# A change to a kernel

A Trainium2 kernel in raw Bass. Each change is traced through the code before it is run; then its result is given, and at the end why.

## The inputs

From the reference program:

~~~python
D_MODEL = 1024
BATCH = 1
SEQ = 256
DEPTH = 2
DA_HEADS = 4
DA_HEAD_DIM = 64
DA_QK_WIDTH = DA_HEADS * 2 * DA_HEAD_DIM
DA_WIDTH = DA_HEADS * 2 * DA_HEAD_DIM
MLA_HEADS = 8
MLA_Q_RANK = 256
MLA_KV_RANK = 128
MLA_NOPE = 64
MLA_ROPE = 32
MLA_V = 64
MLA_QK = MLA_NOPE + MLA_ROPE
MLA_WIDTH = MLA_HEADS * MLA_V
SSM_D_INNER = D_MODEL
SSM_HEAD_DIM = 64
SSM_HEADS = SSM_D_INNER // SSM_HEAD_DIM
SSM_GROUPS = 4
SSM_STATE = 128
SSM_CONV = 4
SSM_CHUNK = 128
SSM_CONV_DIM = SSM_D_INNER + 2 * SSM_GROUPS * SSM_STATE
FFN_DIM = 2816
FFN_CONV = 3
REL_BUCKETS = 32
REL_MAX_DIST = 128
ROPE_THETA = 10000.0
Q_BLOCK = 128
EPS = 1e-6
_IN_SIZES = (DA_QK_WIDTH, DA_QK_WIDTH, DA_WIDTH, MLA_Q_RANK, MLA_KV_RANK, MLA_ROPE,
             SSM_D_INNER, SSM_CONV_DIM, SSM_HEADS, 3 * D_MODEL)
IN_COLS = sum(_IN_SIZES)
_IN_OFFSETS = tuple(int(v) for v in np.cumsum(_IN_SIZES)[:-1])
f32 = jnp.float32
DEPTH_2 = 1
HEAD_DIM = 64
MIX_WIDTH = D_MODEL
A_WIDTH = A_HEADS * HEAD_DIM
def setup_inputs(seed=0):
    out = dict(first_inputs(seed))
    for name, value in second_inputs(seed + 1).items():
        if name != "x":
            out[name + "_2"] = value
    return out
def setup_inputs(seed=0):
    import zlib
    import numpy as np
    out = dict(_drawn_inputs(seed))
    spreads = {}
    factors = {'norm_mix': 3.187,
     'da_q_norm': 8.0,
     'da_k_norm': 5.042,
     'da_subln': 3.604,
     'mla_q_a_norm': 6.997,
     'mla_kv_a_norm': 5.219,
     'mla_q_norm': 5.474,
     'mla_k_norm': 8.0,
     'ssm_conv_b': 3.344,
     'ssm_norm': 2.969,
     'q_norm_g_2': 7.758,
     'k_norm_g_2': 4.533,
     'out_norm_a_g_2': 25.531,
     'out_norm_b_g_2': 25.237,
     'router_group_b_2': 33.344,
     'router_expert_b_2': 51.016,
     'final_norm_g_2': 7.548,
     'norm2_g_2': 8.0}
    for name, (base, spread) in spreads.items():
        noise = np.random.default_rng([zlib.crc32(name.encode()), seed]).standard_normal(out[name].shape)
        drawn = base * np.exp(spread * noise) if base else spread * noise
        out[name] = __import__('jax').numpy.asarray(drawn.astype(out[name].dtype))
    for name, factor in factors.items():
        out[name] = (out[name] * factor).astype(out[name].dtype)
    return out
~~~

## The kernel

This version passes the check below. Parts that the changes do not touch are left out, as marked.

~~~python
from contextlib import ExitStack
import numpy as np
import concourse.bass as bass
from concourse import mybir
F32 = mybir.dt.float32
I32 = mybir.dt.int32
ALU = mybir.AluOpType
ACT = mybir.ActivationFunctionType
AX = mybir.AxisListType.X
P = 128
D = 1024
SEQ = 256
T = SEQ // P
KT = D // P
DEPTH = 2
# ... lines 16 to 18 left out
ML_H, ML_N, ML_R, ML_V = 8, 64, 32, 64
ML_QK = ML_N + ML_R
# ... lines 21 to 143 left out
PAIR_CHUNKS = 3 * AT_ONCE
# ... lines 145 to 148 left out
UNITS = 6 * DEPTH
# ... lines 150 to 186 left out
def program(nc, a, consts, put_rows, out):
    ctx = ExitStack()
    with ctx:
        def sb(name, shape, dt=F32):
            return ctx.enter_context(nc.sbuf_tensor(name, [P] + shape, dt))[:]
        def sem(name):
            return ctx.enter_context(nc.semaphore(name))
        def bc(ap, axis, n):
            ap = ap.unsqueeze(axis)
            shape = list(ap.shape)
            shape[axis] = n
            return ap.to_broadcast(shape)
        def shaped(ap, *shape):
            if len(shape) == 1:
                return ap
            names = "abcd"[:len(shape)]
            return ap.rearrange(f"p ({' '.join(names)}) -> p {' '.join(names)}", **dict(zip(names, shape)))
# ... lines 204 to 231 left out
        yT = sb("yT", [8, SEQ])
        ysT = sb("ysT", [8, SEQ])
        kv = shaped(ysT.rearrange("p a b -> p (a b)"), T, 1024)
# ... lines 235 to 237 left out
        S = view(0, 1024)
        PT = view(1024, 8, P)
# ... lines 240 to 253 left out
        sqk = shaped(yT[:, 0:4].rearrange("p k n -> p (k n)"), T, ML_H, ML_N)
# ... lines 255 to 278 left out
        steps = [yT[:, 4 * i:4 * i + 4, :].rearrange("p h n -> p (h n)") for i in range(2)] + [view(2048 + 1024 * i, 1024) for i in range(6)]
# ... lines 280 to 301 left out
        PT2 = [shaped(yT[:, 4 * i:4 * i + 4, :].rearrange("p h n -> p (h n)"), 8, P) for i in range(2)]
# ... lines 303 to 313 left out
        xg = shaped(yT.rearrange("p h n -> p (h n)"), 2, KT, P)
# ... lines 315 to 320 left out
        sqx3 = shaped(yT.rearrange("p k n -> p (k n)"), T, D)
# ... lines 322 to 336 left out
        psums = sb("psums", [8])
        rps = sb("rps", [8])
# ... lines 339 to 351 left out
        csb = sb("csb", [T, SM_H])
        ecs = sb("ecs", [T, SM_H])
        acc = [ctx.enter_context(nc.psum_tensor(f"acc{b}", [P, 1024], F32))[:] for b in range(2)]
        aux = ctx.enter_context(nc.psum_tensor("aux", [P, 1024], F32))[:]
        aux2 = ctx.enter_context(nc.psum_tensor("aux2", [P, 512], F32))[:]
        pmod = ctx.enter_context(nc.psum_tensor("pmod", [P, 512], F32))[:]
        three_banks = [aux[:, 0:512], aux[:, 512:1024], aux2]
        ident = kc[:, K_ID:K_ID + P]
        tri = kc[:, K_TRI:K_TRI + P]
        landed = [sem(f"landed{s}") for s in range(SLOTS)]
        acc_full = [sem(f"acc_full{b}") for b in range(2)]
        acc_free = [sem(f"acc_free{b}") for b in range(2)]
        dn_done, dn_pair = sem("dn_done"), sem("dn_pair")
        part_ready = sem("part_ready")
        ada_done = sem("ada_done")
        x_in, places_in, vectors_in, rows_in, kc_in = (sem(n) for n in ("x_in", "places_in", "vectors_in", "rows_in", "kc_in"))
        step_ready, bias_full, bias_out, bias_put, bias_in = (sem(n) for n in ("step_ready", "bias_full", "bias_out", "bias_put", "bias_in"))
        early_full, early_out = sem("early_full"), sem("early_out")
        fill = sem("fill")
        c_silu, c_ready, c_in, c_wide, rope_ang, rope_done = sem("c_silu"), sem("c_ready"), sem("c_in"), sem("c_wide"), sem("rope_ang"), sem("rope_done")
        x_sq, x_ss, x_rt, h_scaled, h_ready = (sem(n) for n in ("x_sq", "x_ss", "x_rt", "h_scaled", "h_ready"))
        x_new = sem("x_new")
        al_exp, lam_arg, lam_exp = (sem(n) for n in ("al_exp", "lam_arg", "lam_exp"))
        qk_ss, qk_rt, qk_n = (sem(n) for n in ("qk_ss", "qk_rt", "qk_n"))
        qkT, qkT_out = sem("qkT"), sem("qkT_out")
# ... lines 377 to 386 stand in the diff
        dasel_ready, csT_full, csm_ready, r_full, seg_ready, seg_exp, m_ready, y_full, y_out = (
            sem(n) for n in ("dasel_ready", "csT_full", "csm_ready", "r_full", "seg_ready", "seg_exp", "m_ready", "y_full", "y_out"))
        st_full, st_out, yo_full, yo_out = (sem(n) for n in ("st_full", "st_out", "yo_full", "yo_out"))
        y_gated, y_rt, y_n, ysT_t, ysT_out, ysT_late = (sem(n) for n in ("y_gated", "y_rt", "y_n", "ysT_t", "ysT_out", "ysT_late"))
        merged_b, merged = sem("merged_b"), sem("merged")
        u_tap, u_silu, act_ready = (sem(n) for n in ("u_tap", "u_silu", "act_ready"))
        late_in, a2_n, b2_n, t2, t2_out = (sem(n) for n in ("late_in", "a2_n", "b2_n", "t2", "t2_out"))
        a2_ss, a2_rt = sem("a2_ss"), sem("a2_rt")
        on_full, on_rt, on_n, oT_t, oT_out = (sem(n) for n in ("on_full", "on_rt", "on_n", "oT_t", "oT_out"))
        h2_t, h2_out, lg_full, lg_sub, lg_exp, top_sub, top_exp = (
            sem(n) for n in ("h2_t", "h2_out", "lg_full", "lg_sub", "lg_exp", "top_sub", "top_exp"))
        og_ready, pos_full, routed = sem("og_ready"), sem("pos_full"), sem("routed")
        pm_ready, gx_full, gx_out, pt_full, pt_out = (sem(n) for n in ("pm_ready", "gx_full", "gx_out", "pt_full", "pt_out"))
        spent, g_silu, he_ready, he_t, he_out = (sem(n) for n in ("spent", "g_silu", "he_ready", "he_t", "he_out"))
        expert_in = [sem(f"expert_in{s}") if n is None else landed[n] for s, n in enumerate(RING_OF)]
        part_full, part_out, fold_full = sem("part_full"), sem("part_out"), sem("fold_full")
        yg_out, sc_full, x_added = sem("yg_out"), sem("sc_full"), sem("x_added")
        tok_t, tok_out, x_last, fin_ready, stored = (sem(n) for n in ("tok_t", "tok_out", "x_last", "fin_ready", "stored"))
        shaped_kv = lambda ap: ap.rearrange("p t (h n) -> p t h n", h=ML_H)
        block = ctx.enter_context(nc.Block())
        def release_of(l, name):
            if name.startswith("dn"):
                return dn_done, 6 * l + 6 + int(name[2:]) + 1
            if name.startswith("ada"):
                return part_ready, 12 * l + ADA_AHEAD + ADA_ORDER.index(int(name[3:])) + 1
# ... lines 412 to 414 left out
        def layer_source(name, l):
            def rows_of(w, c0, c1, r0=0, r1=D):
                n = (r1 - r0) // P
                return w[l:l + 1, r0:r1, c0:c1].rearrange("l (k p) n -> p (l k) n", p=P), n * (c1 - c0), n
# ... lines 419 to 447 left out
        def _(sp):
# ... lines 449 to 492 left out
            for i, name in enumerate(MID_CHUNKS):
# ... lines 494 to 498 left out
                w, c0, c1 = {"m_qa": ("w_in_2", 0, 512), "m_kva": ("w_in_2", 512, 768), "m_qb": ("w_in_2", 768, 1280),
                             "m_kb": ("w_in_2", 1280, 1792), "m_vb": ("w_in_2", 1792, 2304),
                             "m_wo0": ("w_out_2", 0, 512), "m_wo1": ("w_out_2", 512, 1024)}[name]
                sp.dma_start(shaped(ring[:, s, 0:KT * (c1 - c0)], KT, c1 - c0),
                             a[w].rearrange("l (k p) n -> p (l k) n", p=P)[:, :, c0:c1]).then_inc(landed[s], 16)
# ... lines 504 to 534 left out
        def _(pe):
            def transposes(ins_outs, signal):
                for src, dst in ins_outs:
                    n = src.shape[0]
                    last = pe.transpose(dst, src, ident[0:n, 0:n])
                last.then_inc(signal, 1)
            pe.wait_ge(fill, 1)
            def norm_sum(before, squared=sqx):
                for k in range(KT):
                    if k % 2 == 0:
                        pe.wait_ge(x_sq, 2 * before + k // 2 + 1)
                    mm = pe.matmul(aux2[:, 0:SEQ], ones, squared[:, k, :], start=(k == 0), stop=(k == KT - 1))
# ... lines 547 to 575 left out
            for l in range(DEPTH):
# ... lines 577 to 583 left out
                def feature_piece(use, j, w, c0, x, fresh=None):
                    n = w.shape[1]
                    for k in range(n):
                        if fresh is not None:
                            pe.wait_ge(h_ready, fresh + k + 1)
                        mm = pe.matmul(acc[LU.buf[use]][:, SEQ * j:SEQ * j + SEQ], w[:, k, c0:c0 + P], x[:, k, :],
# ... lines 590 to 616 left out
                for n in range(4):
                    i, h0 = n // 2, 2 * (n % 2)
                    if n == 3:
                        pe.wait_ge(qkT_out, 4 * l + 1)
                    transposes([(qk[:, i, t, P * (h0 + h):P * (h0 + h) + P], three_banks[n % 3][:, SEQ * h + P * t:SEQ * h + P * t + P])
# ... lines 622 to 643 left out
                def ml_unit(n):
                    return [(0, 0, 8, 1), (1, 0, 4, 2), (1, 4, 4, 2)][n]
                def da_scores(n):
                    t, h0, nh, nk = da_unit(n)
                    for i in range(nh):
                        for m in range(2):
                            mm = pe.matmul(aux[:, 512 * m + P * nk * i:512 * m + P * nk * (i + 1)],
                                           qTa[64 * m:64 * m + 64, h0 + i, P * t:P * t + P],
                                           kTa[64 * m:64 * m + 64, h0 + i, 0:P * nk], start=True, stop=True)
                    mm.then_inc(s_full, 1)
                def ml_scores(n):
                    t, h0, nh, nk = ml_unit(n)
                    for i in range(nh):
                        mm = pe.matmul(aux[:, P * nk * i:P * nk * (i + 1)], qTm[0:ML_QK, h0 + i, P * t:P * t + P],
                                       kTm[0:ML_QK, h0 + i, 0:P * nk], start=True, stop=True)
                    mm.then_inc(s_full, 1)
                def prob_transposes(count):
                    transposes([(S[:, P * i:P * i + P], aux[:, P * i:P * i + P]) for i in range(count)], t_full)
                def values(n, unit, width, v):
                    t, h0, nh, nk = unit
                    pe.wait_ge(t_out, l * 6 + n + 1)
                    if n:
                        pe.wait_ge(o_out, l * 6 + n)
                    for i in range(nh):
                        for k in range(nk):
                            mm = pe.matmul(aux2[:, width * i:width * i + width], PT[:, i * nk + k, :], v(h0 + i, k),
                                           start=(k == 0), stop=(k == nk - 1))
                    mm.then_inc(o_full, 1)
# ... lines 672 to 678 stand in the diff
                gate_pieces("gb1", 0, 3)
                pe.wait_ge(oa_n, l + 1)
                transposes([(o[:, t, P * j:P * j + P], aux[:, SEQ * j + P * t:SEQ * j + P * t + P])
                            for j in range(4) for t in range(T)], yaT_t)
                gate_pieces("gb1", 3, 4)
                pe.wait_ge(yaT_out, l + 1)
                pe.wait_ge(m_n, l + 1)
                for i in range(8):
                    if i >= 3:
                        pe.wait_ge(mT_out, 8 * l + i - 2)
# ... lines 689 to 695 stand in the diff
                    for u in range(2):
                        if n < 2:
                            if u == 0:
                                open_acc(f"z{n}")
                            token_piece(f"z{n}", u, 512 * u, w, hT)
                        else:
                            open_acc(f"ba{u}")
# ... lines 703 to 719 stand in the diff
                gate_pieces("xbc3", 0, 4)
                pe.wait_ge(xs_out, 2 * l + 1)
                xs_transposes(1)
                pe.wait_ge(xb_ready, 4 * l + 3)
# ... lines 724 to 729 stand in the diff
                    for g in range(SM_G):
                        mm = pe.matmul(aux2[:, P * g:P * g + P], xb[:, 8 + g, P * t:P * t + P],
                                       xb[:, 12 + g, P * t:P * t + P], start=True, stop=True)
                    mm.then_inc(cb_full, 1)
                def decays(hc):
                    pe.wait_ge(csm_ready, 4 * l + hc + 1)
                    for g in range(2):
                        pe.matmul(aux[:, 512 * g:512 * g + 512], ones[64 * g:64 * g + 64, :],
                                  csm[64 * g:64 * g + 64].rearrange("p h n -> p (h n)"), start=True, stop=True).then_inc(r_full, 1)
                def diagonal(hc):
                    t, h0 = hc // 2, 8 * (hc % 2)
                    pe.wait_ge(m_ready, 4 * l + hc + 1)
                    if hc == 0 or hc == 2:
                        pe.wait_ge(cb_out, 2 * l + t + 1)
                    else:
                        pe.wait_ge(y_out, 4 * l + hc)
                    for h in range(8):
                        mm = pe.matmul(aux2[:, SM_D * h:SM_D * h + SM_D], E[:, h, :],
                                       xdt[:, t, SM_D * (h0 + h):SM_D * (h0 + h + 1)], start=True, stop=True)
                    mm.then_inc(y_full, 1)
                pe.wait_ge(dasel_ready, l + 1)
                for hc in range(4):
                    mm = pe.matmul(pmod[:, P * hc:P * hc + P], dasel[:, hc, :], tri, start=True, stop=True)
                mm.then_inc(csT_full, 1)
# ... lines 754 to 759 left out
                for j in range(4):
                    feature_piece("bb1", j, w, 512 + P * j, yT[:, 4:8, :])
# ... lines 762 to 789 left out
                transposes([(y[:, 1, P * k:P * k + P], aux2[:, P * k:P * k + P]) for k in range(4)], ysT_t)
# ... lines 791 to 893 left out
            for u in range(8):
                pe.wait_ge(p_exp, UNITS + u + 1)
                if u:
                    pe.wait_ge(t_out, UNITS + 2 * u)
                for m in range(2):
                    transposes([(S2[u % 2][:, P * i:P * i + P], aux[:, P * i:P * i + P]) for i in range(4 * m, 4 * m + 4)], t_full)
# ... lines 900 to 905 left out
                if u:
                    pe.wait_ge(o_out, UNITS + u)
                for m in range(2):
                    pe.wait_ge(t_out, UNITS + 2 * u + m + 1)
                    for i in range(2):
                        head = 4 * (u % 2) + 2 * i + m
                        for k in range(T):
                            v = va2[:, k, D2 * (head // 4):D2 * (head // 4 + 1)] if u < 4 else vb2[:, k, D2 * head:D2 * head + D2]
                            mm = pe.matmul(aux2[:, D2 * (2 * i + m):D2 * (2 * i + m + 1)], PT2[u % 2][:, 2 * (2 * m + i) + k, :], v,
                                           start=(k == 0), stop=(k == T - 1))
                mm.then_inc(o_full, 1)
# ... lines 917 to 963 left out
            def hidden(c0, b, dst):
                for e in range(AT_ONCE):
                    static_in(c0 + e)
                for k in range(KT):
                    for e in range(AT_ONCE):
                        w = shaped(slots8[(c0 + e) % W_SLOTS], KT, DE)
# ... lines 970 to 992 left out
            def turn():
                transposes([(he[:, P * j:P * j + P], aux2[:, P * j:P * j + P]) for j in range(4)], he_t)
            def down(c0):
                for e in range(AT_ONCE):
                    static_in(c0 + e)
                for k in range(4):
                    for n in range(2):
                        for e in range(AT_ONCE):
                            w = shaped(slots8[(c0 + e) % W_SLOTS], 4, D)
# ... lines 1002 to 1017 left out
            for q in range(PAIRS):
                b, c0 = q % 2, PAIR_CHUNKS * q
                pe.wait_ge(gx_out, q + 1)
                hidden(c0, b, acc[b][:, 0:512])
# ... lines 1022 to 1026 left out
                hidden(c0 + AT_ONCE, b, acc[b][:, 512:1024])
# ... lines 1028 to 1040 left out
                down(c0 + 2 * AT_ONCE)
# ... lines 1042 to 1071 left out
        def _(act_):
            act = act_
            copy = lambda dst, src: act.activation(dst, src, ACT.Copy)
# ... lines 1075 to 1089 left out
            root(rstd, aux2[:, 0:SEQ], D, (x_rt, 1))
            for g in range(STEP_GROUPS):
                act.wait_ge(bias_full, 2 * g + 2)
                copy(bias1[:, g, :] if g < 4 else bias0[:, g - 4, :], acc[1][:, 512 * (g % 2):512 * (g % 2) + 512]).then_inc(bias_out, 1)
            act.drain().then_inc(acc_free[1], 1)
            for l in range(DEPTH):
# ... lines 1096 to 1112 left out
                def exps(n, blocks):
                    act.wait_ge(s_max, l * 6 + n + 1)
                    for i, s in enumerate(blocks):
                        last = act.activation(s, s, ACT.Exp, bias=nmx[:, i:i + 1], accum_out=psums[:, i:i + 1])
                    last.then_inc(p_exp, 1)
                def take_transposes(n, count):
                    act.wait_ge(t_full, l * 6 + n + 1)
                    copy(PT[:, 0:count, :], shaped(aux[:, 0:P * count], count, P)).then_inc(t_out, 1)
                def norm_root():
                    squares(4 * l + 2)
                    act.wait_ge(x_ss, 2 * l + 2)
                    root(rstd, aux2[:, 0:SEQ], D, (x_rt, 1))
# ... lines 1125 to 1146 left out
                for i, name in enumerate(("q", "k")):
                    for t in range(T):
                        src = full(name, t)[:, 512 * t:512 * t + 512]
                        copy(qk[:, i, t, :], src)
# ... lines 1151 to 1156 left out
                for t in range(T):
                    last = copy(va[:, t, :], full("v", t)[:, 512 * t:512 * t + 512])
# ... lines 1159 to 1161 left out
                for t in range(T):
                    src = full("ml", t)[:, 512 * t:512 * t + ML_W + SM_H]
                    copy(ml[:, t, :], src)
                    for i, (c0, c1) in enumerate(((0, Q_RANK), (Q_RANK, Q_RANK + KV_RANK), (Q_RANK + KV_RANK, ML_W))):
                        last = act.activation(junk[:, ML_W * t + c0:ML_W * t + c1], src[:, c0:c1], ACT.Square, accum_out=ssl[:, t, i:i + 1])
# ... lines 1167 to 1170 left out
                for n in range(4):
                    act.wait_ge(qkT, 4 * l + n + 1)
                    dst = (qTa, kTa)[n // 2][:, 2 * (n % 2):2 * (n % 2) + 2, :].rearrange("p h n -> p (h n)")
                    i = act.activation(dst, three_banks[n % 3], ACT.Copy, scale=wqk) if n < 2 else copy(dst, three_banks[n % 3])
                    i.then_inc(qkT_out, 1)
                act.wait_ge(cT_t, l + 1)
                for j, c in enumerate((V_QA, V_QA + 1, V_KVA)):
                    last = act.activation(cT[:, j, :], aux[:, SEQ * j:SEQ * j + SEQ], ACT.Copy, scale=cc[:, c:c + 1])
                last.then_inc(cT_out, 1)
                act.wait_ge(dt_abs, l + 1)
                act.activation(dt, dt, ACT.Exp)
                act.drain()
                act.activation(dt, dt, ACT.Ln, bias=epsc[:, 1:2]).then_inc(dt_ln, 1)
                for t in range(T):
                    copy(qb[:, t].rearrange("p h n -> p (h n)"), full(f"uq{t}", 0)[:, 0:768]).then_inc(*free(f"uq{t}"))
                for t in range(T):
                    copy(kv[:, t, :], full(f"ukv{t}", 0)).then_inc(*free(f"ukv{t}"))
                act.drain()
                act.activation(sqq, qb, ACT.Square)
                act.activation(sqk, shaped_kv(kv)[:, :, :, 0:ML_N], ACT.Square).then_inc(m_sq, 1)
                act.wait_ge(cs_out, l + 1)
                act.activation(ecs, csb, ACT.Exp).then_inc(ecs_out, 1)
                for n, filler in enumerate(("ga0", "ga1", "gb0")):
                    t, h0, nh, nk = [(0, 0, 4, 1), (1, 0, 2, 2), (1, 2, 2, 2)][n]
                    K = P * nk
                    exps(n, [S[:, 512 * m + K * i:512 * m + K * (i + 1)] for m in range(2) for i in range(nh)])
                    if n == 0:
                        act.wait_ge(m_ss, l + 1)
                        root(rs[:, 0:32], ss[:, 0:32], ML_QK, (m_rt, 1))
                    gate(filler, 0, 2)
                    take_transposes(n, 4)
                    gate(filler, 2, 4)
                    act.wait_ge(o_full, l * 6 + n + 1)
                    for i in range(nh):
                        act.activation(junk[:, 512 * (n % 2) + P * i:512 * (n % 2) + P * (i + 1)], aux2[:, P * i:P * i + P], ACT.Square, accum_out=sso[:, t, h0 + i:h0 + i + 1])
                    copy(o[:, t, P * h0:P * (h0 + nh)], aux2[:, 0:P * nh]).then_inc(o_out, 1)
                act.drain()
                root(sso, sso, 2 * DA_D, (oa_rt, 1))
                gate("gb1", 0, 2)
                act.wait_ge(yaT_t, l + 1)
                act.activation(yT[:, 0:4, :].rearrange("p h n -> p (h n)"), aux, ACT.Copy, scale=subw).then_inc(yaT_out, 1)
                gate("gb1", 2, 4)
                for i in range(8):
                    act.wait_ge(mT_t, 8 * l + i + 1)
                    dst, t, h0 = (qTm, kTm)[i // 4], i // 2 % 2, 4 * (i % 2)
                    copy(dst[0:ML_QK, h0:h0 + 4, P * t:P * t + P], shaped(three_banks[i % 3], 4, P)[0:ML_QK]).then_inc(mT_out, 1)
                for n in range(3):
                    t, h0, nh, nk = [(0, 0, 8, 1), (1, 0, 4, 2), (1, 4, 4, 2)][n]
                    exps(3 + n, [S[:, P * nk * i:P * nk * (i + 1)] for i in range(nh)])
                    for u in range(T):
                        if n < 2:
                            src = full(f"z{n}", u)[:, 512 * u:512 * u + 512]
                            act.activation(zb[:, u, 512 * n:512 * n + 512], src, ACT.Tanh, scale=0.5).then_inc(z_tanh, 1)
                        if u == 0:
                            take_transposes(3 + n, 8)
                def conv_silu(c):
                    for j in range(4):
                        f = 4 * c + j
                        act.activation(xb[:, f, :], full(f"xbc{c}", j | 1)[:, SEQ * j:SEQ * j + SEQ], ACT.Identity,
                                       scale=swh[:, 48 + f:49 + f], bias=swh[:, 64 + f:65 + f]).then_inc(tap0, 1)
                    freed(f"xbc{c}")
                    act.activation(th, xb[:, 4 * c:4 * c + 4, :].rearrange("p h n -> p (h n)"), ACT.Tanh).then_inc(c_tanh, 1)
                def take_xs(t):
# ... lines 1234 to 1241 stand in the diff
                conv_silu(3)
                take_xs(1)
                act.wait_ge(bm_t, l + 1)
                copy(bmt, aux2).then_inc(bm_out, 1)
                def seg_exps(hc):
                    act.wait_ge(seg_ready, 4 * l + hc + 1)
                    act.activation(E, E, ACT.Exp).then_inc(seg_exp, 1)
                def squares_y(part):
                    t = part and 1
                    act.wait_ge(y_gated, 3 * l + part + 1)
                    for g in ((0, 1, 2, 3), (0, 1), (2, 3))[part]:
                        act.activation((th, sqy)[t][:, 256 * g:256 * g + 256], y[:, t, 256 * g:256 * g + 256], ACT.Square,
                                       accum_out=ss[:, SM_G * t + g:SM_G * t + g + 1])
                    act.drain()
                def root_y(part):
                    c0, c1 = ((0, 4), (4, 6), (6, 8))[part]
                    root(rs[:, c0:c1], ss[:, c0:c1], D // SM_G, (y_rt, 1))
                def take_ysT(turn):
                    act.wait_ge(ysT_t, 3 * l + turn)
                    t = turn > 1
                    for k in range(4):
                        last = act.activation(ysT[:, k, P * t:P * t + P], (aux, aux2)[t][:, P * k:P * k + P], ACT.Copy, scale=cc[:, V_SN + k:V_SN + k + 1])
                    last.then_inc(ysT_out, 1)
                seg_exps(0)
# ... lines 1266 to 1269 left out
                copy(stT, aux).then_inc(st_out, 1)
# ... lines 1271 to 1295 left out
                root(rstd, aux2[:, 0:SEQ], D, (x_rt, 1))
            def square_x(n):
                squares(4 * DEPTH + 2 * (n - 1), (sqx, sqx2)[n - 1])
            def root_x(n):
                act.wait_ge(x_ss, 2 * DEPTH + n)
                root(rstd, aux2[:, 0:SEQ], D, (x_rt, 1))
# ... lines 1302 to 1304 left out
            for t in range(T):
                src = mid_full("m_qa", t)[:, 512 * t:512 * t + 512]
                copy(qa2[:, t, :], src)
                last = act.activation(sqa2[:, t, :], src, ACT.Square)
            last.then_inc(acc_free[MU.buf["m_qa"]], 1)
            for t in range(T):
                src = mid_full("m_kva", t)[:, 512 * t:512 * t + 256]
                copy(ka2[:, t, :], src[:, 0:P])
                act.activation(sqk2[:, t, :], src[:, 0:P], ACT.Square)
                last = copy(va2[:, t, :], src[:, P:2 * P])
# ... lines 1315 to 1322 left out
            act.activation(rps[:, 0:1], epsc[:, 0:1], ACT.Exp)
            act.wait_ge(t2, 1)
            copy(qTa2.rearrange("p h n -> p (h n)"), aux).then_inc(t2_out, 1)
            copy(vb2[:, 0, :], mid_full("m_vb", 0)[:, 0:512])
            act.wait_ge(t2, 2)
            copy(kTa2.rearrange("p h n -> p (h n)"), aux[:, 0:512]).then_inc(t2_out, 1)
            copy(vb2[:, 1, :], mid_full("m_vb", 1)[:, 512:1024]).then_inc(acc_free[MU.buf["m_vb"]], 1)
# ... lines 1330 to 1334 left out
            for u in range(8):
                act.wait_ge(s_max, UNITS + u + 1)
                for i in range(4):
                    s = S2[u % 2][:, SEQ * i:SEQ * i + SEQ]
                    last = act.activation(s, acc[1 - u % 2][:, SEQ * i:SEQ * i + SEQ] if u < 4 else s, ACT.Exp,
                                          bias=nmx[:, 4 * (u % 2) + i:4 * (u % 2) + i + 1], accum_out=psums[:, 4 * (u % 2) + i:4 * (u % 2) + i + 1])
                last.then_inc(p_exp, 1)
                for m in range(2):
                    act.wait_ge(t_full, UNITS + 2 * u + m + 1)
                    copy(PT2[u % 2][:, 4 * m:4 * m + 4, :], shaped(aux[:, 512 * m:512 * m + 512], 4, P)).then_inc(t_out, 1)
# ... lines 1345 to 1353 left out
            for t in range(T):
                copy(x_tok[:, t, :], acc[1 - t]).then_inc(tok_out, 1)
            for t in range(T):
                act.wait_ge(h2_t, t + 1)
                copy(shaped(h2t[:, t, :], KT, P), aux.rearrange("p (m k) -> p k m", k=KT)).then_inc(h2_out, 1)
# ... lines 1359 to 1362 left out
            def take_gathered(b, bank, n):
                act.wait_ge(gx_full, n)
                copy(xg[:, b], shaped(acc[bank], KT, P)).then_inc(gx_out, 1)
                act.wait_ge(pt_full, n)
                copy(pmT[:, b], pmod[:, 256:256 + SEQ]).then_inc(pt_out, 1)
# ... lines 1368 to 1370 left out
            def turn_back(n):
                act.wait_ge(he_t, n)
                copy(heT, shaped(aux2, 4, P)).then_inc(he_out, 1)
            def take_down(whole):
                act.wait_ge(spent, whole)
                copy(ygs, aux).then_inc(yg_out, 1)
# ... lines 1377 to 1385 left out
            with act.Fori(0, trips) as i:
                take_gathered(0, 1, i + (PAIRS + 1))
                for m, part in enumerate((hs, he)):
                    act.wait_ge(part_full, i * (3 * PARTS) + PARTS * (m + 1))
                    copy(part, acc[0][:, 512 * m:512 * m + 512]).then_inc(part_out, 1)
# ... lines 1391 to 1394 left out
                copy(ygs, aux).then_inc(yg_out, 1)
# ... lines 1396 to 1412 left out
        def _(dve):
# ... lines 1414 to 1472 left out
            dve.reciprocal(rstd, rstd)
# ... lines 1474 to 1487 left out
            for l in range(DEPTH):
# ... lines 1489 to 1498 left out
                def invert_root(n):
                    dve.wait_ge(x_rt, 2 * l + n + 1)
                    dve.reciprocal(rstd, rstd)
# ... lines 1502 to 1551 left out
                dve.reciprocal(rs[:, 0:32], rs[:, 0:32])
# ... lines 1553 to 1560 left out
                dve.reciprocal(rsl[:, :, 0:2], rsl[:, :, 0:2])
# ... lines 1562 to 1572 left out
                tt(krr, ml[:, :, Q_RANK + KV_RANK:ML_W], bc(rc[:, R_MK + ML_N:R_MK + ML_QK], 1, T), ALU.mult)
# ... lines 1574 to 1591 left out
                def latent_norms():
                    dve.wait_ge(m_rt, l + 1)
                    dve.reciprocal(rs[:, 0:32], rs[:, 0:32])
                    D_()
                    tt(qheads, qheads, bc(rs[:, 0:16], 2, ML_QK), ALU.mult)
                    for t in range(T):
                        tt(kb[:, t, :, 0:ML_N], shaped_kv(kv)[:, t, :, 0:ML_N], bc(rs[:, 16 + 8 * t:24 + 8 * t], 2, ML_N), ALU.mult)
                        tt(kb[:, t, :, ML_N:], bc(krr[:, t, :], 1, ML_H), bc(rs[:, 16 + 8 * t:24 + 8 * t], 2, ML_R), ALU.mult)
                    D_()
                def latent_gains():
                    tt(qheads, qheads, bc(rc[:, R_MQ:R_MQ + ML_QK], 1, T * ML_H), ALU.mult)
                    tt(kheads[:, :, 0:ML_N], kheads[:, :, 0:ML_N], bc(rc[:, R_MK:R_MK + ML_N], 1, T * ML_H), ALU.mult)
                    D_()
                def latent_rope():
                    rope(qb[:, :, :, ML_N:ML_N + 16], qb[:, :, :, ML_N + 16:], bc(rcos, 2, ML_H), bc(rsin, 2, ML_H), tmp1, tmp2, rot1)
                    D_().then_inc(m_n, 1)
                for n in range(3):
                    t, h0, nh, nk = [(0, 0, 4, 1), (1, 0, 2, 2), (1, 2, 2, 2)][n]
                    K = P * nk
                    k0 = P if t else 0
                    dve.wait_ge(s_full, l * 6 + n + 1)
                    maps = [shaped(S[:, 512 * m:512 * m + K * nh], nh, K) for m in range(2)]
                    for m in range(2):
                        tt(maps[m], shaped(aux[:, 512 * m:512 * m + K * nh], nh, K), biasm[:, h0:h0 + nh, k0:k0 + K], ALU.add)
                    D_()
                    for m in range(2):
                        last = dve.tensor_reduce(nmx[:, nh * m:nh * m + nh], maps[m], AX, ALU.max, negate=True)
                    last.then_inc(s_max, 1)
                    if n == 0:
                        latent_sums()
                    dve.wait_ge(p_exp, l * 6 + n + 1)
                    dve.reciprocal(rps[:, 0:2 * nh], psums[:, 0:2 * nh])
                    D_()
                    ts(nlr[:, 0:nh], rps[:, nh:2 * nh], lamv[:, 7:8], None, ALU.mult)
                    D_()
                    for i in range(nh):
                        ts(maps[1][:, i, :], maps[1][:, i, :], nlr[:, i:i + 1], None, ALU.mult)
                    D_()
                    for i in range(nh):
                        last = stt(maps[0][:, i, :], maps[0][:, i, :], rps[:, i:i + 1], maps[1][:, i, :], ALU.mult, ALU.add)
                    last.then_inc(w_mix, 1)
                    (latent_norms, latent_gains, latent_rope)[n]()
                dve.wait_ge(oa_rt, l + 1)
                dve.reciprocal(sso, sso)
                D_()
                heads = o.rearrange("p t (h d) -> p (t h) d", d=2 * DA_D)
                tt(heads, heads, bc(sso.rearrange("p t h -> p (t h)"), 2, 2 * DA_D), ALU.mult).then_inc(oa_n, 1)
                for n in range(3):
                    t, h0, nh, nk = [(0, 0, 8, 1), (1, 0, 4, 2), (1, 4, 4, 2)][n]
                    K = P * nk
                    dve.wait_ge(s_full, l * 6 + 3 + n + 1)
                    mask = kc[:, K_CM + (P if t else 0):K_CM + (P if t else 0) + K]
# ... lines 1644 to 1649 stand in the diff
                            part = zb[:, u, 512 * n:512 * n + 512]
                            last = stt(part, part, 1.0, acc[LU.buf[f"z{n}"]][:, 512 * u:512 * u + 512], ALU.add, ALU.mult)
                        last.then_inc(*free(f"z{n}"))
                    else:
# ... lines 1654 to 1665 stand in the diff
                        d = 3 - k
                        for j in range(4):
                            f = 4 * c + j
                            last = stt(xb[:, f, d:], acc[LU.buf[f"xbc{c}"]][:, SEQ * j:SEQ * j + SEQ - d], swh[:, 16 * k + f:16 * k + f + 1],
                                       xb[:, f, d:], ALU.mult, ALU.add)
                        if k:
                            D_()
                    last.then_inc(*free(f"xbc{c}"))
                    dve.wait_ge(c_tanh, 4 * l + c + 1)
                    part = xb[:, 4 * c:4 * c + 4, :].rearrange("p h n -> p (h n)")
                    stt(part, th, 1.0, part, ALU.add, ALU.mult).then_inc(xb_ready, 1)
                    if c < 3:
                        ada(7 + c)
                def select_heads():
                    dve.memset(dasel, 0.0)
                    D_()
                    for hc in range(4):
                        t, h0 = hc // 2, 8 * (hc % 2)
                        last = dve.tensor_copy(dasel[:, hc, :].rearrange("p (g j) -> p g j", g=2)[:, :, 0:4], shaped(da[:, t, h0:h0 + 8], 2, 4))
                    last.then_inc(dasel_ready, 1)
                def spread_sums(hc):
                    if hc == 0:
                        dve.wait_ge(csT_full, l + 1)
                    tt(csm, bc(pmod[:, P * hc:P * hc + P], 1, 4), bc(kc[:, K_ROW:K_ROW + 4], 2, P), ALU.mult).then_inc(csm_ready, 1)
                def take_cb(t):
                    dve.wait_ge(cb_full, 2 * l + t + 1)
                    tt(cbm, shaped(aux2, SM_G, P), bc(tri, 1, SM_G), ALU.mult).then_inc(cb_out, 1)
# ... lines 1693 to 1695 left out
                def gate_y(part):
                    t, c0, c1 = ((0, 0, D), (1, 0, 512), (1, 512, D))[part]
                    stt(y[:, t, c0:c1], y[:, t, c0:c1], 0.5, zb[:, t, c0:c1], ALU.mult, ALU.mult).then_inc(y_gated, 1)
                def norm_y(part):
# ... lines 1700 to 1702 left out
                    dve.reciprocal(r_, r_)
# ... lines 1704 to 1721 left out
                for hc in range(4):
                    t, h0 = hc // 2, 8 * (hc % 2)
                    dve.wait_ge(r_full, 8 * l + 2 * hc + 2)
                    tt(E, shaped(aux, 8, P), bc(csb[:, t, h0:h0 + 8], 2, P), ALU.subtract)
# ... lines 1726 to 1729 left out
                    half_y, half_x = y[:, t, SM_D * h0:SM_D * (h0 + 8)], xs[:, t, SM_D * h0:SM_D * (h0 + 8)]
                    tt(shaped(half_y, 8, SM_D), shaped(half_x, 8, SM_D), bc(rc[:, R_SD + h0:R_SD + h0 + 8], 2, SM_D), ALU.mult)
                    D_()
                    dve.wait_ge(seg_exp, 4 * l + hc + 1)
                    if t == 0:
                        tt(xe[:, h0:h0 + 8, :], shaped(xdt[:, t, SM_D * h0:SM_D * (h0 + 8)], 8, SM_D),
# ... lines 1736 to 1738 left out
                    tt(groups, groups, bc(cbm[:, h0 // 4:h0 // 4 + 2, :], 2, 4), ALU.mult).then_inc(m_ready, 1)
# ... lines 1740 to 1751 left out
                    tt(half_y, half_y, aux2, ALU.add).then_inc(y_out, 1)
# ... lines 1753 to 1813 left out
            def norm_x(n, gain):
                dve.wait_ge(x_rt, 2 * DEPTH + n)
                dve.reciprocal(rstd, rstd)
# ... lines 1817 to 1825 left out
            dve.tensor_reduce(ss[:, 16:20], sqk2.rearrange("p t (h d) -> p (t h) d", d=D2), AX, ALU.add).then_inc(a2_ss, 1)
            dve.wait_ge(a2_rt, 1)
            dve.reciprocal(rs[:, 0:20], rs[:, 0:20])
            D_()
            qh, kh = qa2.rearrange("p t (h d) -> p (t h) d", d=D2), ka2.rearrange("p t (h d) -> p (t h) d", d=D2)
            tt(qh, qh, bc(rs[:, 0:16], 2, D2), ALU.mult)
            tt(kh, kh, bc(rs[:, 16:20], 2, D2), ALU.mult)
            D_()
            tt(qh, qh, bc(qn2, 1, 16), ALU.mult)
            tt(kh, kh, bc(kn2, 1, 4), ALU.mult)
            D_()
            def rope2(x, heads, cos, sin):
                v = x.rearrange("p t (h s d) -> p t h s d", s=2, d=32)
                c, s = (bc(shaped(kc[:, at:at + 64], T, 32), 2, heads) for at in (cos, sin))
                rope(v[:, :, :, 0, :], v[:, :, :, 1, :], c, s, rt1[:, :, 0:heads], rt2[:, :, 0:heads], rr1[:, :, 0:heads])
            rope2(qa2, H2, K_AC, K_AS)
            rope2(ka2, 2, K_AC, K_AS)
            for i in range(2):
                for t in range(T):
                    dve.tensor_copy(kd2[:, t, :, i, :], shaped(ka2[:, t, :], 2, D2))
            D_().then_inc(a2_n, 1)
            for name in ("m_qb", "m_kb"):
                dve.wait_ge(acc_free[MU.buf[name]], MU.turn[name] + 1)
            rope2(qb2, H2, K_LC, K_LS)
            rope2(kb2, H2, K_LC, K_LS)
            D_().then_inc(b2_n, 1)
            def take_output(u):
                t, n = u // 2 % 2, u // 4
                dve.wait_ge(o_full, UNITS + u + 1)
                dst = o2[n][:, t, 256 * (u % 2):256 * (u % 2) + 256].rearrange("p (i m d) -> p i m d", i=2, m=2)
                r = rps[:, 4 * (u % 2):4 * (u % 2) + 4].rearrange("p (m i) -> p i m", m=2)
                tt(dst, shaped(aux2[:, 0:256], 2, 2, D2), bc(r, 3, D2), ALU.mult).then_inc(o_out, 1)
            def norm_output(n):
                dve.wait_ge(on_rt, n + 1)
                dve.reciprocal(ssq[:, n, :], ssq[:, n, :])
                D_()
                for t in range(T):
                    last = ts(o2[n][:, t, :], o2[n][:, t, :], ssq[:, n, t:t + 1], None, ALU.mult)
                last.then_inc(on_n, 1)
            def output_T(n):
                dve.wait_ge(oT_t, n + 1)
                gain = cols2[:, (W_OA, W_OB)[n]:(W_OA, W_OB)[n] + 4]
                tt(hT[:, 4 * n:4 * n + 4, :], shaped((aux, acc[0])[n], 4, SEQ), bc(gain, 2, SEQ), ALU.mult).then_inc(oT_out, 1)
            def take_linear(n):
                dve.wait_ge(t2, 3 + n)
                j0, dst = 2 * (n % 2), (qTb2, kTb2)[n // 2]
                dve.tensor_copy(dst[:, j0:j0 + 2, :], shaped(pmod, 2, SEQ)).then_inc(t2_out, 1)
            def largest(u):
                b, t = u % 2, u // 2 % 2
                dve.wait_ge(s_full, UNITS + u + 1)
                src = shaped(acc[1 - b], 4, SEQ)
                if u >= 4:
                    dst = shaped(S2[b], 4, SEQ)
                    tt(dst, src, bc(kc[:, K_LNC + SEQ * t:K_LNC + SEQ * (t + 1)], 1, 4), ALU.add)
                    D_()
                    src = dst
                dve.tensor_reduce(nmx[:, 4 * b:4 * b + 4], src, AX, ALU.max, negate=True).then_inc(s_max, 1)
            largest(0)
            for u in range(8):
# ... lines 1885 to 1893 left out
                dve.wait_ge(p_exp, UNITS + u + 1)
                dve.reciprocal(rps[:, 4 * b:4 * b + 4], psums[:, 4 * b:4 * b + 4])
# ... lines 1896 to 1941 left out
            dve.reciprocal(gp, gp)
# ... lines 1943 to 1945 left out
            dve.reciprocal(w1, w1)
# ... lines 1947 to 2036 left out
            for t in range(T):
                dve.wait_ge(x_rt, 2 * DEPTH + 2 + t + 1)
                dve.reciprocal(ssq[:, 0, t:t + 1], ssq[:, 0, t:t + 1])
# ... lines 2040 to 2067 left out
~~~

## The check

Each version is built for the chip and then run in the instruction-level simulator with its race detector on. The run must end, and the outputs must be finite and agree with the reference within bounds. A version can fail by a data race, a semaphore race, a deadlock, NaN or inf, wrong values, a read of memory that it has not written, or a refusal by the build. The simulator fills memory that was never written with NaN and refuses most reads of bytes that still belong to an earlier tile.

## Change 1, to the kernel above

~~~diff
--- before.py
+++ after.py
@@ -377,10 +377,9 @@
         ml_rt, c_n, cT_t, cT_out = (sem(n) for n in ("ml_rt", "c_n", "cT_t", "cT_out"))
         dt_abs, dt_ln, dt_ready = (sem(n) for n in ("dt_abs", "dt_ln", "dt_ready"))
         s_full, s_max, p_exp, w_mix = (sem(n) for n in ("s_full", "s_max", "p_exp", "w_mix"))
-        t_full, t_out, o_full, o_out = (sem(n) for n in ("t_full", "t_out", "o_full", "o_out"))
+        t_full, t_out, o_full, o_out, mo_full = (sem(n) for n in ("t_full", "t_out", "o_full", "o_out", "mo_full"))
         oa_rt, oa_n, yaT_t, yaT_out = (sem(n) for n in ("oa_rt", "oa_n", "yaT_t", "yaT_out"))
         m_sq, m_ss, m_rt, m_n, mT_t, mT_out = (sem(n) for n in ("m_sq", "m_ss", "m_rt", "m_n", "mT_t", "mT_out"))
-        ybT_t, ybT_out = sem("ybT_t"), sem("ybT_out")
         z_tanh, tap0, c_tanh, xb_ready = (sem(n) for n in ("z_tanh", "tap0", "c_tanh", "xb_ready"))
         xsT_t, xs_out, cs_full, cs_out, ecs_out = (sem(n) for n in ("xsT_t", "xs_out", "cs_full", "cs_out", "ecs_out"))
         bm_t, bm_out, cb_full, cb_out = (sem(n) for n in ("bm_t", "bm_out", "cb_full", "cb_out"))
@@ -672,7 +671,7 @@
                 for n, filler in enumerate(("ga0", "ga1", "gb0")):
                     da_scores(n)
                     gate_pieces(filler, 0, 3)
-                    pe.wait_ge(w_mix, l * 3 + n + 1)
+                    pe.wait_ge(w_mix, l * 6 + n + 1)
                     prob_transposes(4)
                     gate_pieces(filler, 3, 4)
                     values(n, da_unit(n), 2 * DA_D, lambda h, k: va[:, k, 2 * DA_D * h:2 * DA_D * (h + 1)])
@@ -689,7 +688,18 @@
                     src, t, h0 = (qb, kb)[i // 4], i // 2 % 2, 4 * (i % 2)
                     transposes([(src[:, t, h0 + h, :], three_banks[i % 3][0:ML_QK, P * h:P * h + P]) for h in range(4)], mT_t)
                 pe.wait_ge(mT_out, 8 * l + 8)
-                v_of = lambda h, k: kv[:, k, P * h + ML_N:P * h + P]
+                def ml_values(n):
+                    t, h0, nh, nk = ml_unit(n)
+                    pe.wait_ge(t_out, l * 6 + 3 + n + 1)
+                    pe.wait_ge(o_out, l * 6 + 3 + n)
+                    for i in range(0, nh, 2):
+                        for k in range(nk):
+                            for e in range(2):
+                                h = h0 + i + e
+                                mm = pe.matmul(aux2[ML_V * e:ML_V * e + ML_V, P * (i // 2):P * (i // 2) + P], kv[:, k, P * h + ML_N:P * h + P],
+                                               PT[:, (i + e) * nk + k, :], start=(k == 0), stop=(k == nk - 1))
+                                if k == nk - 1 and i == nh - 2:
+                                    mm.then_inc(mo_full, 1)
                 for n in range(3):
                     ml_scores(n)
                     w = shaped(arrived(f"z{n}"), KT, 512) if n < 2 else shaped(arrived("ba"), 4, D)
@@ -703,17 +713,13 @@
                             for j in range(4):
                                 feature_piece(f"ba{u}", j, w, 512 * u + P * j, yT[:, 0:4, :])
                         if u == 0:
-                            pe.wait_ge(p_exp, l * 6 + 3 + n + 1)
+                            pe.wait_ge(w_mix, l * 6 + 3 + n + 1)
                             prob_transposes(8)
-                    values(3 + n, ml_unit(n), ML_V, v_of)
+                    ml_values(n)
                 gate_pieces("xbc0", 0, 4)
-                pe.wait_ge(o_out, l * 6 + 6)
-                transposes([(o[:, t, P * j:P * j + P], aux[:, SEQ * j + P * t:SEQ * j + P * t + P])
-                            for j in range(4) for t in range(T)], ybT_t)
                 gate_pieces("xbc1", 0, 4)
                 gate_pieces("xbc2", 0, 4)
                 pe.wait_ge(xb_ready, 4 * l + 2)
-                pe.wait_ge(ybT_out, l + 1)
                 def xs_transposes(t):
                     transposes([(xb[:, k, P * t:P * t + P], aux[:, P * k:P * k + P]) for k in range(KT)], xsT_t)
                 xs_transposes(0)
@@ -724,6 +730,7 @@
                 transposes([(xb[:, 8 + g, 0:P], aux2[:, P * g:P * g + P]) for g in range(SM_G)], bm_t)
                 w = shaped(arrived("bb"), 4, D)
                 open_acc("bb0")
+                pe.wait_ge(o_out, l * 6 + 6)
                 for j in range(4):
                     feature_piece("bb0", j, w, P * j, yT[:, 4:8, :])
                 def cb(t):
@@ -1234,8 +1241,6 @@
                     act.wait_ge(xsT_t, 2 * l + t + 1)
                     copy(xs[:, t, :], aux).then_inc(xs_out, 1)
                 conv_silu(0)
-                act.wait_ge(ybT_t, l + 1)
-                copy(yT[:, 4:8, :].rearrange("p h n -> p (h n)"), aux).then_inc(ybT_out, 1)
                 conv_silu(1)
                 conv_silu(2)
                 take_xs(0)
@@ -1644,6 +1649,10 @@
                     tt(shaped(S, nh, K), shaped(aux, nh, K), bc(mask, 1, nh), ALU.add)
                     D_()
                     dve.tensor_reduce(nmx[:, 0:nh], shaped(S, nh, K), AX, ALU.max, negate=True).then_inc(s_max, 1)
+                    dve.wait_ge(p_exp, l * 6 + 3 + n + 1)
+                    dve.reciprocal(rps[:, 0:nh], psums[:, 0:nh])
+                    D_()
+                    tt(shaped(S, nh, K), shaped(S, nh, K), bc(rps[:, 0:nh], 2, K), ALU.mult).then_inc(w_mix, 1)
                     if n < 2:
                         for u in range(T):
                             dve.wait_ge(z_tanh, 4 * l + 2 * n + u + 1)
@@ -1654,12 +1663,9 @@
                         for u in range(2):
                             part = gates[:, 0, 4 * u:4 * u + 4, :].rearrange("p k n -> p (k n)")
                             stt(part, part, 1.0, full(f"ba{u}", 3), ALU.add, ALU.mult).then_inc(*free(f"ba{u}"))
-                    dve.wait_ge(p_exp, l * 6 + 3 + n + 1)
-                    dve.reciprocal(rps[:, 0:nh], psums[:, 0:nh])
-                    D_()
-                    dve.wait_ge(o_full, l * 6 + 3 + n + 1)
-                    tt(shaped(o[:, t, ML_V * h0:ML_V * (h0 + nh)], nh, ML_V), shaped(aux2[:, 0:ML_V * nh], nh, ML_V),
-                       bc(rps[:, 0:nh], 2, ML_V), ALU.mult).then_inc(o_out, 1)
+                    dve.wait_ge(mo_full, 6 * l + 2 * n + 2)
+                    c0 = 4 + h0 // 2
+                    dve.tensor_copy(yT[:, c0:c0 + nh // 2, P * t:P * t + P], shaped(aux2[:, 0:P * nh // 2], nh // 2, P)).then_inc(o_out, 1)
                 for c in range(4):
                     dve.wait_ge(tap0, 16 * l + 4 * c + 4)
                     for k in (2, 1, 0):
~~~

### Trace

1. Hunks, in the diff's order.
- Semaphores: `mo_full` is added, and `ybT_t` and `ybT_out` are dropped.
- PE, first attention: the wait on `w_mix` goes from `l * 3 + n + 1` to `l * 6 + n + 1`.
- PE: `v_of` gives way to `ml_values`. It writes `aux2` at partitions 64e..64e+63, reads `kv` and `PT`, waits on `t_out` and `o_out`, and increments `mo_full`.
- PE, second attention: the wait before `prob_transposes(8)` moves from `p_exp` to `w_mix`, and `values(3 + n, ...)` becomes `ml_values(n)`. The `o` transposes and both waits beside them are removed.
- PE: `pe.wait_ge(o_out, l * 6 + 6)` is added before the `bb0` pieces.
- ACT: the `ybT_t` wait and the copy into `yT[:, 4:8]` are removed.
- DVE: S is now normalised in place with `w_mix`. The final multiply into `o` becomes a `tensor_copy` from `aux2` into `yT[:, 4:8]`, gated by `mo_full`.

2. Count of `w_mix`. The DVE loop over the first attention increments it three times per layer (`last.then_inc(w_mix, 1)`), and the new loop three more. Layer 0 gives 1, 2, 3, then 4, 5, 6. Layer 1 gives 7..12. PE waits for 6l+n+1 = 1, 2, 3 and 6l+3+n+1 = 4, 5, 6 in layer 0, and 7..12 in layer 1. Each wait names its own increment.

3. Count of `mo_full`. The increment stands under `if k == nk - 1 and i == nh - 2`, inside the loop over e, so it fires twice per unit. Unit 0 has nh=8, nk=1: i=6, k=0, e=0 and 1. Units 1 and 2 have nh=4, nk=2: i=2, k=1, e=0 and 1. Layer 0 totals are 2, 4, 6, and layer 1 totals 8, 10, 12. DVE waits for 6l+2n+2 = 2, 4, 6 and 8, 10, 12. These agree.

4. Are the new matmuls legal? The stationary operand is `kv[:, k, P*h+64:P*h+128]`, [128, 64]. The moving operand is `PT[:, ...]`, [128, 128]. The output is [64, 128] at start partition 0 or 64, a permitted column tile. Unit 0 uses columns 0..511, exactly one bank. With nk=2 the order is k=0 e=0, k=0 e=1, k=1 e=0, k=1 e=1. The Trainium skill's PSUM page says a first matmul clears bits only over the bank in the quadrants it writes, so e=1 touches quadrants 2 and 3 and leaves the open group in 0 and 1 alone. A pair finishes before the next pair starts. Accumulation is sound.

5. Does the layout match what `bb0` reads? Head h0+i+e lands at partitions 64e, column block i/2. DVE copies to chunk 4+h0//2+i/2, token block t. Unit 0 fills chunks 4..7 at t=0, unit 1 chunks 4, 5 at t=1, and unit 2 chunks 6, 7 at t=1. Feature 64h falls in chunk h//2 at row 64(h%2), the same arrangement the removed transposes made. The copy shapes are [128, 4, 128] and [128, 2, 128] on both sides.

6. Softmax on S. ACT takes the exponentials and sums and signals `p_exp`. DVE then inverts, drains through `D_()`, multiplies and increments `w_mix`, and PE transposes after that wait. Indices of `PT`: the transposed block is i*nk+k, and the matmul reads (i+e)*nk+k. These agree. The next write of `psums` needs the next `s_max`, issued by DVE after it has read the sums.

7. Can the second attention of layer 0 stall? ACT runs the exponentials before it asks for z, and DVE's `w_mix` needs only `p_exp`. PE then needs `w_mix`, `t_full` feeds ACT, and `t_out` feeds `ml_values`. DVE frees z or ba before it waits on `mo_full`. For n=0, `ml_values` wants `o_out` >= 3, which ACT gave in the first attention. For n=1 and n=2 it wants 4 and 5, from DVE's copies. No cycle shows here.

8. Reuse of `aux2` after the last copy: the `bm_t` transposes write it before the moved `o_out` wait. Is the DVE read finished? PE has by then passed `xb_ready` >= 4l+3, which DVE raises from instructions queued after that copy, with drains between. That closes it.

9. Which waits went with the removed `values(3 + n, ...)`? That helper ended in `mm.then_inc(o_full, 1)`. Before the change `o_full` rose six times per layer: three from the first attention and three from the second. The old DVE wait `l * 6 + 3 + n + 1` confirms that numbering. `ml_values` raises only `mo_full`, so `o_full` now rises three times per layer.

10. Who still waits on `o_full`? ACT, in the first attention: `act.wait_ge(o_full, l * 6 + n + 1)`. No hunk touches it. Layer 0 waits for 1, 2, 3, and `values` gives 1, 2, 3. In layer 1 with n=0 ACT waits for 7, while the count enters at 3 and `values(0, ...)` makes it 4.

11. Can PE supply the other three? In layer 1 PE proceeds to n=1, where `values` holds `if n: pe.wait_ge(o_out, l * 6 + n)`, that is 7. `o_out` stands at 6 after layer 0 (three from ACT, three from DVE). Its seventh increment is ACT's `copy(o[:, t, ...], ...).then_inc(o_out, 1)`, queued behind ACT's wait for `o_full` >= 7. PE therefore cannot issue a fifth `o_full` increment before ACT moves, and at latest stops there. DVE does not increment `o_full` in its printed lines. Both queues stand still: ACT at 4 of 7, PE short of `o_out` 7.

12. Could a left-out line add three increments? The passing version's numbering was exact with the printed helper calls, and the diff adds none. The later `take_output` wait, `UNITS + u + 1` = 13 for u=0, also assumed twelve earlier increments, where only six would now come.

13. Weighing. Layer 0 shows no fault in the counts, the PSUM tiles, the layout or the legality of operands. The left-out view definitions could hide an alias of `yT[:, 4:8]`, but nothing printed shows one. The stranded `o_full` numbering is certain on every schedule: the run is expected to stop in the first attention unit of layer 1, with ACT waiting for 7. The forecast is a deadlock.

Verdict before the run: it deadlocks (chance of passing: 3 in 100).

### Result

The version deadlocked.

~~~text
DeadlockException: Deadlock detected!
simulate(): machine quiescent with 53 timeline(s) still parked — deadlock:
  core 0 I-204: parked on SemWait { wait: SyncWait { sync_type: semaphore, id: 105, ant_name: Some("acc_full1"), wait_mode: sem_ge_imm, wait_value: Some(74), wait_reg: None }, receive_overhead_ns: 0 }
  core 0 I-2463: parked on SemWait { wait: SyncWait { sync_type: semaphore, id: 155, ant_name: Some("w_mix"), wait_mode: sem_ge_imm, wait_value: Some(8), wait_reg: None }, receive_overhead_ns: 29 }
  core 0 I-6499: parked on SemWait { wait: SyncWait { sync_type: semaphore, id: 158, ant_name: Some("o_full"), wait_mode: sem_ge_imm, wait_value: Some(7), wait_reg: None }, receive_overhead_ns: 8 }
[cut]
~~~

## Trying a fix

Steps 9 to 12 found this fault. I-6499 is ACT at `o_full` 7, layer 1, n=0. I-2463 is PE at `w_mix` 8, n=1, one wait before the predicted `o_out` stop. Both printed waits, ACT's and `take_output`'s, need three `o_full` increments per layer.

~~~diff
--- before.py
+++ after.py
@@ -1208,5 +1208,5 @@
                     take_transposes(n, 4)
                     gate(filler, 2, 4)
-                    act.wait_ge(o_full, l * 6 + n + 1)
+                    act.wait_ge(o_full, l * 3 + n + 1)
                     for i in range(nh):
                         act.activation(junk[:, 512 * (n % 2) + P * i:512 * (n % 2) + P * (i + 1)], aux2[:, P * i:P * i + P], ACT.Square, accum_out=sso[:, t, h0 + i:h0 + i + 1])
@@ -1858,5 +1858,5 @@
             def take_output(u):
                 t, n = u // 2 % 2, u // 4
-                dve.wait_ge(o_full, UNITS + u + 1)
+                dve.wait_ge(o_full, 3 * DEPTH + u + 1)
                 dst = o2[n][:, t, 256 * (u % 2):256 * (u % 2) + 256].rearrange("p (i m d) -> p i m d", i=2, m=2)
                 r = rps[:, 4 * (u % 2):4 * (u % 2) + 4].rearrange("p (m i) -> p i m", m=2)
~~~

ACT now waits for 1..3 and 4..6, which `values` supplies, and `take_output` waits for 7..14 after six earlier increments. `o_out`, `t_out` and `p_exp` keep six per layer, so their waits stay. The risks are a left-out wait on `o_full` with the old numbering and a hidden alias of `yT[:, 4:8]`, now written earlier. Neither shows in printed lines, so a pass is likely. Chance of passing: 86 in 100.

The patched version passed the check.

The pass confirms that the `o_full` numbering was the fault. The patch cures it, adds no order and gives up nothing; the two edits were not tested apart, and the version was not run on a chip. "need three" is false: both old waits counted six per layer. "one wait before" is false: `values` waits for `t_out` before `o_out`. "Neither shows in printed lines" is false for the alias: `steps[1]` covers `yT[:, 4:8]`.

## Why change 1 failed

The rule comes from the code: a wait for at least a count must be met by increments that were issued before it or that can be issued while the waiter stands still. Before the change, the second attention's `values` calls supplied the other three increments per layer and so protected these waits. The Trainium skill's page on debugging hangs lists an unsatisfiable set of semaphore waits as a cause, so a chip would be expected to hang too (not run).

The trace in hindsight. The forecast of a deadlock was right. Steps 9 and 10 decided it and hold.

Step 11 is inexact in "PE short of `o_out` 7". PE stops earlier, at `pe.wait_ge(w_mix, l * 6 + n + 1)`, before `values(1, ...)` is called. ACT's next `exps` is queued behind its own wait, so the cycle runs through `p_exp` and `w_mix`. Step 13 is false in "nothing printed shows one": the printed `steps[1]`, `PT2[1]`, `xg` and `sqx3` all cover `yT[:, 4:8]`.

The second stranded wait, which step 12 names, is real but was not reached in the first run; the patched version starts it at 7. The printed uses of `PT2` and `xg` come after the layer loop; where the other two views are used stands in left-out lines, so the printed code does not settle the doubt in step 13. The passing run shows no fault there in the simulator only.

To carry over. When a helper that raises a shared counting semaphore is replaced by one that raises another, recount every remaining wait on the old semaphore, in the second layer and in the later phases as well as in the first.
